# A change to a kernel

A Trainium2 kernel in Tile. Each change is traced through the code before it is run; then its result is given, and at the end why.

## The inputs

From the reference program:

~~~python
D_MODEL = 2048
BATCH = 1
SEQ = 256
DEPTH = 1
CHUNK = 64
Q_BLOCK = 128
ROPE_THETA = 10000.0
EPS = 1e-6
DA_HEADS = 8
DA_HEAD_DIM = 128
DA_V_DIM = 2 * DA_HEAD_DIM
DA_QK_WIDTH = DA_HEADS * 2 * DA_HEAD_DIM
DA_WIDTH = DA_HEADS * DA_V_DIM
RW_HEAD_DIM = 64
RW_HEADS = D_MODEL // RW_HEAD_DIM
RW_WIDTH = RW_HEADS * RW_HEAD_DIM
RW_DECAY_RANK = max(32, int(round(math.sqrt(D_MODEL) * 1.8 / 32)) * 32)
RW_AAA_RANK = max(32, int(round(math.sqrt(D_MODEL) * 1.8 / 32)) * 32)
RW_GATE_RANK = max(32, int(round(0.6 * D_MODEL ** 0.8 / 32)) * 32)
RW_GN_EPS = 1e-5 * RW_HEAD_DIM
RW_TOTAL = 3 * RW_WIDTH + RW_DECAY_RANK + RW_AAA_RANK + RW_GATE_RANK
D_FF = -(-8 * D_MODEL // (3 * 256)) * 256
OFF_DA_Q = 0
OFF_DA_K = OFF_DA_Q + DA_QK_WIDTH
OFF_DA_V = OFF_DA_K + DA_QK_WIDTH
OFF_RW = OFF_DA_V + DA_WIDTH
OFF_GATE = OFF_RW + RW_TOTAL
N_IN = OFF_GATE + 2 * D_MODEL
kernel_name = "hybrid_diffattn_rwkv7_gated_block"
_drawn_inputs = setup_inputs
def setup_inputs(seed: int = 0) -> dict:
    key = jax.random.key(seed)
    ks = jax.random.split(key, 28)
    L = DEPTH
    def nrm(k, shape, scale):
        return jax.random.normal(k, shape, jnp.float32) * scale
    return {
        "x": nrm(ks[0], (BATCH, SEQ, D_MODEL), 1.0),
        "w_in": nrm(ks[1], (L, D_MODEL, N_IN), D_MODEL ** -0.5),
        "b_gate": nrm(ks[2], (L, 2 * D_MODEL), 0.01),
        "g_mix_pre": 1.0 + nrm(ks[3], (L, D_MODEL), 0.05),
        "g_mix_post": 1.0 + nrm(ks[4], (L, D_MODEL), 0.05),
        "g_ffn_pre": 1.0 + nrm(ks[5], (L, D_MODEL), 0.05),
        "g_ffn_post": 1.0 + nrm(ks[6], (L, D_MODEL), 0.05),
        "da_lambda_q": nrm(ks[7], (L, 2, DA_HEAD_DIM), 0.1),
        "da_lambda_k": nrm(ks[8], (L, 2, DA_HEAD_DIM), 0.1),
        "da_subln_g": 1.0 + nrm(ks[9], (L, DA_V_DIM), 0.05),
        "rw_mu": jax.random.uniform(ks[10], (L, RW_TOTAL), jnp.float32),
        "rw_w0": jax.random.uniform(ks[11], (L, RW_WIDTH), jnp.float32, minval=-6.0, maxval=0.0),
        "rw_w_up": nrm(ks[12], (L, RW_DECAY_RANK, RW_WIDTH), 0.5 * RW_DECAY_RANK ** -0.5),
        "rw_a0": nrm(ks[13], (L, RW_WIDTH), 0.1),
        "rw_a_up": nrm(ks[14], (L, RW_AAA_RANK, RW_WIDTH), 0.5 * RW_AAA_RANK ** -0.5),
        "rw_g_up": nrm(ks[15], (L, RW_GATE_RANK, RW_WIDTH), RW_GATE_RANK ** -0.5),
        "rw_k_k": 0.85 + nrm(ks[16], (L, RW_WIDTH), 0.05),
        "rw_k_a": 1.0 + nrm(ks[17], (L, RW_WIDTH), 0.05),
        "rw_r_k": nrm(ks[18], (L, RW_HEADS, RW_HEAD_DIM), 0.1),
        "rw_ln_w": 1.0 + nrm(ks[19], (L, RW_WIDTH), 0.05),
        "rw_ln_b": nrm(ks[20], (L, RW_WIDTH), 0.01),
        "w_branch_a": nrm(ks[21], (L, DA_WIDTH, D_MODEL), DA_WIDTH ** -0.5),
        "w_branch_b": nrm(ks[22], (L, RW_WIDTH, D_MODEL), RW_WIDTH ** -0.5),
        "w_out": nrm(ks[23], (L, D_MODEL, D_MODEL), D_MODEL ** -0.5),
        "w_ffn_in": nrm(ks[24], (L, D_MODEL, 2 * D_FF), D_MODEL ** -0.5),
        "w_ffn_out": nrm(ks[25], (L, D_FF, D_MODEL), D_FF ** -0.5),
    }
def setup_inputs(seed=0):
    import zlib
    import numpy as np
    out = dict(_drawn_inputs(seed))
    spreads = {}
    factors = {'b_gate': 8.0, 'rw_w_up': 4.958, 'rw_a0': 2.768, 'rw_k_k': 3.264, 'rw_ln_b': 8.0}
    for name, (base, spread) in spreads.items():
        noise = np.random.default_rng([zlib.crc32(name.encode()), seed]).standard_normal(out[name].shape)
        drawn = base * np.exp(spread * noise) if base else spread * noise
        out[name] = __import__('jax').numpy.asarray(drawn.astype(out[name].dtype))
    for name, factor in factors.items():
        out[name] = (out[name] * factor).astype(out[name].dtype)
    return out
~~~

## The kernel

This version passes the check below. Parts that the changes do not touch are left out, as marked.

~~~python
import math
from contextlib import ExitStack
import numpy as np
import concourse.bass as bass
import concourse.tile as tile
from concourse import mybir
from concourse._compat import with_exitstack
F32 = mybir.dt.float32
F32R = mybir.dt.float32r
I32 = mybir.dt.int32
AF = mybir.ActivationFunctionType
ALU = mybir.AluOpType
AX = mybir.AxisListType
SGL = 5
WARM0 = 80
WARM1 = 20
WB = 2
YB = 2
GD = 4
STAG = 1.6
ORDER = [0, 1, 100, 2, 3, 101, 4, 5, 102, 6, 7, 103, 8, 9, 104, 10, 11, 105, 12, 13, 14, 15, 106, 107]
PINV, PCH = 0, -10000
P = 128
D = 2048
T = 256
NK = D // P
DFF = 5632
NF = DFF // P
NH = 8
NG = 16
CH = 64
NC = T // CH
KAPPA = math.exp(-0.5)
SCALE = 1.0 / math.sqrt(128.0)
LAMBDA_INIT = 0.8 - 0.6 * math.exp(0.0)
VS = {mybir.EngineType.DVE, mybir.EngineType.Activation}
NEG = float(np.finfo(np.float32).min)
RW_GN_EPS = 1e-5 * 64
EPS = 1e-6
BKC, UVC, ARC, SW = 256, 384, 512, 640
IW = 512
_VEC = [("mu_r", 16), ("mu_k", 16), ("mu_v", 16), ("mu_l", 4), ("w0", 16), ("a0", 16), ("k_k", 16),
        ("k_a", 16), ("r_k", 16), ("ln_w", 16), ("ln_b", 16), ("b_gate", 32), ("g_mix", 16),
        ("g_ffn", 16), ("subln", 2), ("lq", 2), ("lk", 2)]
VOFF, NV = {}, 0
# ... lines 46 to 48 left out
class Stack:
    def __init__(self, first, second, n):
        self.first, self.second, self.n = first, second, n
    def __getitem__(self, key):
        i = key[1]
        t, i = (self.first, i) if i < self.n else (self.second, i - self.n)
        return t[(key[0], i) + tuple(key[2:])]
@with_exitstack
def hybrid_block(ctx: ExitStack, tc: tile.TileContext, io):
    nc = tc.nc
    pool = ctx.enter_context
    const = pool(tc.tile_pool(name="const", bufs=1))
    ring = pool(tc.tile_pool(name="ring", bufs=3))
    dram = pool(tc.tile_pool(name="dram", bufs=1, space=bass.MemoryType.DRAM))
    psum = pool(tc.tile_pool(name="psum", bufs=2, space=bass.MemoryType.PSUM))
    def bank(tag):
        return psum.tile([P, 512], F32, tag=tag, name=tag, bufs={"acc": 3, "mm": 3, "tr": 2}[tag])
    hctx = ExitStack()
    const2 = hctx.enter_context(tc.tile_pool(name="const2", bufs=1, side="right", reuse_waits="tile"))
    cst = const2.tile([P, 4 * P + 3 * T + 2], F32, tag="cst", name="cst")
    bones = cst[:, 0:128]
    ones = cst[:, 128:256]
    gmask = cst[:, 256:384]
    cmat = cst[:, 384:512]
    cosT = cst[:, 512:768]
    sinT = cst[:, 768:1024]
    smask = cst[:, 1024:1280]
    hsel = cst[:, 1280:1282]
    ident = const.tile([P, P], F32, tag="ident", name="ident")
    vec = const.tile([P, NV], F32, tag="vec", name="vec")
    def v(name, i=0, n=1):
        return vec[:, VOFF[name] + i:VOFF[name] + i + n]
    mhalf = const.tile([P, 8], F32, tag="mhalf", name="mhalf")
    nc.gpsimd.memset(mhalf, -0.5)
    warm = const.tile([P, P], mybir.dt.bfloat16, tag="warm", name="warm")
    nc.vector.memset(warm, 1.0)
    def keep_warm(n):
        out = bank("acc")
        for _ in range(n):
            mm = nc.tensor.matmul(out[:, 0:P], lhsT=warm, rhs=warm, start=True, stop=True)
        return mm
    def unit_parts(src):
        raw = ring.tile([P, 1024], F32, tag="raw", name="raw", bufs=4)
        nc.sync.dma_start(out=raw, in_=src)
        hi = ring.tile([P, 1024], F32R, tag="hi", name="hi", bufs=4)
        lo = ring.tile([P, 1024], F32R, tag="lo", name="lo", bufs=4)
        return (hi, lo, lambda: nc.scalar.activation(hi, raw, AF.Copy),
                lambda: nc.vector.tensor_tensor(out=lo, in0=raw, in1=hi.bitcast(F32), op=ALU.subtract))
    def unit(src):
        hi, lo, fill_hi, fill_lo = unit_parts(src)
        with tc.high_priority(offset=3000):
            fill_hi()
            fill_lo()
        return hi, lo
    def step_t(out, hi, lo, kk, xT, k, nk):
        nc.tensor.matmul(out, lhsT=hi[:, kk * P:(kk + 1) * P], rhs=xT[:, k, :], start=(k == 0), stop=False)
        nc.tensor.matmul(out[:, 0:T], lhsT=lo[:, kk * P:(kk + 1) * P], rhs=xT[:, k, 0:T], start=False, stop=(k == nk - 1))
    def total(out):
        t = ring.tile([P, T], F32, tag="sum", name="sum", bufs=4)
        nc.scalar.copy(t, out[:, T:2 * T])
        nc.vector.tensor_tensor(out=t, in0=out[:, 0:T], in1=t, op=ALU.add)
        return t
    def project_t(src, base, xT, nk, tag="acc"):
        out = bank(tag)
        for u in range(nk // 8):
            hi, lo = unit(src[base * (nk // 8) + u])
            for kk in range(8):
                step_t(out, hi, lo, kk, xT, u * 8 + kk, nk)
        return total(out)
    def project_many(src, bases, xT, nk, first=None):
        outs = [bank("acc") for _ in bases]
        for u in range(nk // 8):
            ws = []
            for b in bases:
                ws.append(first.pop(0) if first else unit(src[b * (nk // 8) + u]))
            for kk in range(8):
                for out, (hi, lo) in zip(outs, ws):
                    step_t(out, hi, lo, kk, xT, u * 8 + kk, nk)
        return [total(out) for out in outs]
    def project_rows(outs, src, base, xT, nk, width, banks_shared=False, tail=0):
        per = 1024 // width
        n = nk // per
        def part(u, j, hi, lo):
            for kk in range(per):
                k = u * per + kk
                wh, wl = hi[:, kk * width:(kk + 1) * width], lo[:, kk * width:(kk + 1) * width]
                for jj in j:
                    xh = xT[:, k, jj * P:(jj + 1) * P]
                    xl = xT[:, k, T + jj * P:T + (jj + 1) * P]
                    for i, (x, w) in enumerate(((xh, wh), (xh, wl), (xl, wh))):
                        first = k == 0 and i == 0 and (jj == 0 or not banks_shared)
                        mm = nc.tensor.matmul(outs[jj], lhsT=x, rhs=w, start=first,
                                              stop=(k == nk - 1 and i == 2 and (jj == 1 or not banks_shared)))
            return mm
        held = []
        for u in range(n):
            hi, lo = unit(src[base + u])
            if u < n - tail:
                part(u, (0, 1), hi, lo)
            else:
                held.append((u, hi, lo))
        if tail:
            for u, hi, lo in held:
                mm = part(u, (0,), hi, lo)
            with tc.issue_after(mm.ins):
                for u, hi, lo in held:
                    part(u, (1,), hi, lo)
    def split(dst, src, scale=1.0):
        nc.scalar.activation(dst[:, 0:T], src, AF.Copy, scale=scale)
        nc.vector.scalar_tensor_tensor(out=dst[:, T:2 * T], in0=src, scalar=scale, in1=dst[:, 0:T].bitcast(F32),
                                       op0=ALU.mult, op1=ALU.subtract)
    def product(out, w, parts):
        terms = [t for i, x in parts for t in ((i, x[:, 0:T]), (i, x[:, T:2 * T]), (T + i, x[:, 0:T]))]
        for n, (i, x) in enumerate(terms):
            nc.tensor.matmul(out, lhsT=w[:, i:i + P], rhs=x, start=(n == 0), stop=(n == len(terms) - 1))
    def at(priority):
        return tc.high_priority(offset=tc.cur_priority - priority)
    def rsqrt_heads(small, sq, scale, add, floor, out, n=2):
        sp = bank("mm")
        for j in range(n):
            nc.tensor.matmul(sp[:, 2 * j:2 * j + 2], lhsT=sq[:, j * P:(j + 1) * P], rhs=hsel, start=True, stop=True)
        r = small.tile([P, 2 * n], F32, tag="rs_r", name="rs_r", bufs=2)
        if floor is None:
            nc.vector.tensor_scalar(out=r, in0=sp[:, 0:2 * n], scalar1=scale, scalar2=add, op0=ALU.mult, op1=ALU.add)
        else:
            nc.vector.tensor_scalar(out=r, in0=sp[:, 0:2 * n], scalar1=floor, scalar2=None, op0=ALU.max)
        q = small.tile([P, 2 * n], F32, tag="rs_q", name="rs_q", bufs=2)
        nc.gpsimd.tensor_tensor(out=q, in0=r, in1=mhalf[:, 0:2 * n], op=ALU.pow)
        e = small.tile([P, 2 * n, 64], F32, tag="rs_e", name="rs_e", bufs=4 // n)
        nc.scalar.copy(e, q[:, :, None].to_broadcast([P, 2 * n, 64]))
        for j in range(n):
            nc.tensor.transpose(out=out[:, j * P:(j + 1) * P], in_=e[:, 2 * j:2 * j + 2, :], identity=ident)
    def rstd_of(small, ss, n, eps, width=1):
        r = small.tile([P, width], F32, tag="rstd", name="rstd", bufs=2)
        nc.vector.tensor_scalar(out=r, in0=ss, scalar1=1.0 / n, scalar2=eps, op0=ALU.mult, op1=ALU.add)
        q = small.tile([P, width], F32, tag="rstdq", name="rstdq", bufs=2)
        nc.gpsimd.tensor_tensor(out=q, in0=r, in1=mhalf[:, 0:width], op=ALU.pow)
        return q
    def rstd_sum(small, parts, tag):
        ss = small.tile([P, 1], F32, tag=tag, name=tag, bufs=2)
        nc.vector.tensor_reduce(out=ss, in_=parts, axis=AX.X, op=ALU.add)
        return rstd_of(small, ss, D, EPS)
    class Norm:
        def __init__(self, work, x2, parts, xT, gain):
            self.work, self.x2, self.parts, self.xT, self.gain, self.q = work, x2, parts, xT, gain, {}
            self.xn = work.tile([P, 2, D], F32, tag="xn", name="xn")
        def rstd(self, j):
            self.q[j] = rstd_sum(self.work, self.parts[:, j], "ss")
        def scaled(self, j, i, engine):
            cs = slice(i * T, (i + 1) * T)
            if engine is nc.scalar:
                nc.scalar.activation(self.xn[:, j, cs], self.x2[:, j, cs], AF.Copy, scale=self.q[j])
            else:
                engine.tensor_scalar(out=self.xn[:, j, cs], in0=self.x2[:, j, cs], scalar1=self.q[j], scalar2=None, op0=ALU.mult)
        def out(self, i):
            for k in (2 * i, 2 * i + 1):
                tp = bank("tr" if k % 5 in (1, 3) else "mm")[:, 0:T]
                for j in range(2):
                    nc.tensor.transpose(out=tp[:, j * P:(j + 1) * P], in_=self.xn[:, j, k * P:(k + 1) * P], identity=ident)
                split(self.xT[:, k], tp, scale=v(self.gain, k))
        def finish(self, extra):
            self.scaled(1, 0, nc.vector)
            self.scaled(1, 1, nc.scalar)
            self.scaled(1, 2, nc.vector)
            for i in range(-1, 8):
                if i >= 0:
                    self.out(i)
                for f in extra.get(i, ()):
                    f()
                if 0 <= i and i + 3 < 8:
                    self.scaled(1, i + 3, nc.vector if i % 2 else nc.scalar)
    def post_norm_add(work, src, xT, nk, y, x2, gain, done, between=None, tail=None):
        gb = work.tile([P, D], F32, tag="gb", name="gb")
        nc.scalar.dma_start(out=gb, in_=gain)
        ssl = work.tile([P, 2, 4], F32, tag="ssl", name="ssl")
        slabs = [slice(sl * 512, (sl + 1) * 512) for sl in range(4)]
        def squares(acc, sl, j):
            nc.scalar.activation(y[:, j, slabs[sl]], acc[j], AF.Square, accum_out=ssl[:, j, sl:sl + 1])
        def gained(acc, sl, j):
            nc.vector.tensor_tensor(out=y[:, j, slabs[sl]], in0=acc[j], in1=gb[:, slabs[sl]], op=ALU.mult)
        def add(sl, j, q):
            cs = slabs[sl]
            nc.vector.scalar_tensor_tensor(out=x2[:, j, cs], in0=y[:, j, cs], scalar=q, in1=x2[:, j, cs], op0=ALU.mult, op1=ALU.add)
        for sl in range(4):
            acc = [bank("acc"), bank("acc")]
            project_rows(acc, src, sl * (nk // 2), xT, nk, 512, tail=3 if sl == 3 else 0)
            if sl < 3:
                for j in range(2):
# ... lines 237 to 240 left out
        pre = work.tile([P, 2], F32, tag="pre", name="pre")
        nc.vector.tensor_reduce(out=pre, in_=ssl[:, :, 0:3], axis=AX.X, op=ALU.add)
        nc.vector.tensor_scalar(out=pre, in0=pre, scalar1=1.0 / D, scalar2=EPS, op0=ALU.mult, op1=ALU.add)
        def rstd(j):
            r = work.tile([P, 1], F32, tag="rstd", name="rstd", bufs=2)
            nc.vector.tensor_scalar(out=r, in0=ssl[:, j, 3:4], scalar1=1.0 / D, scalar2=pre[:, j:j + 1], op0=ALU.mult, op1=ALU.add)
            q = work.tile([P, 1], F32, tag="rstdq", name="rstdq", bufs=2)
            nc.gpsimd.tensor_tensor(out=q, in0=r, in1=mhalf[:, 0:1], op=ALU.pow)
            return q
        with tc.high_priority(offset=4000), tc.manual_schedule(engines=VS):
# ... lines 251 to 267 left out
    img = [dram.tile([NC, P, 2, IW], F32, tag=f"img{p}", name=f"img{p}") for p in range(NG // 2)]
    tb_d = [dram.tile([64, CH, P], F32, tag=f"tb{b}", name=f"tb{b}") for b in range(2)]
    oa_d = dram.tile([P, NK, T], F32, tag="oa_d", name="oa_d")
    bv_d = dram.tile([P, NK, T], F32, tag="bv_d", name="bv_d")
    ob_d = dram.tile([P, NK, T], F32, tag="ob_d", name="ob_d")
    pcs = const2.tile([64, NC - 2, NG, 2], F32, tag="pcs", name="pcs")
    sg = const2.tile([P, 2, 2 * T], F32R, tag="sg", name="sg")
    with tc.tile_pool(name="hpool", bufs=1) as hpool:
        hT = hpool.tile([P, NK, 2 * T], F32R, tag="H", name="hT")
        with tc.tile_pool(name="pre", bufs=1) as pre:
            keep_warm(WARM0)
            x_sb = pre.tile([P, 2, D], F32, tag="x", name="x_sb")
            xsq = pre.tile([P, 512], F32, tag="xsq", name="xsq")
            ssl = pre.tile([P, 2, 4], F32, tag="ssp", name="ssp")
# ... lines 282 to 298 left out
        omu = const2.tile([P, 52], F32, tag="omu", name="omu")
        nc.vector.tensor_scalar(out=omu, in0=vec[:, 0:52], scalar1=-1.0, scalar2=1.0, op0=ALU.mult, op1=ALU.add)
        hb = const2.tile([P, 64], F32, tag="hb", name="hb")
        nc.vector.tensor_scalar(out=hb[:, 0:32], in0=v("w0", 0, 32), scalar1=0.5, scalar2=None, op0=ALU.mult)
        nc.vector.tensor_scalar(out=hb[:, 32:64], in0=v("b_gate", 0, 32), scalar1=0.5, scalar2=None, op0=ALU.mult)
        hka = const2.tile([P, 34], F32, tag="hka", name="hka")
# ... lines 305 to 307 left out
        arena = hpool.tile([P, 8192], F32, tag="X", name="arena")
# ... lines 309 to 311 left out
        def inv_load(b):
            for s in range(0, CH, 16):
                for q in range(2):
                    nc.scalar.dma_start(out=lt[q * 64:(q + 1) * 64, s:s + 16], in_=tb_d[b][:, s:s + 16, 0:CH])
        def inv_step(b, s):
            n, m = s // 2 + 1, CH - 1 - s
            tv = tmi[:, 0:n * m].rearrange("p (j t) -> p j t", j=n)
            nc.vector.tensor_tensor(out=tv, in0=xt[:, 0:n, s:s + 1].to_broadcast([P, n, m]),
                                    in1=lt[:, s:s + 1, s + 1:CH].to_broadcast([P, n, m]), op=ALU.mult)
            nc.vector.tensor_tensor(out=xt[:, 0:n, s + 1:CH], in0=xt[:, 0:n, s + 1:CH], in1=tv, op=ALU.add)
        def inv_begin(b):
            nc.gpsimd.memset(xt, 0.0)
            f = xt.rearrange("p a b -> p (a b)")
            nc.gpsimd.memset(f[0:64, 0::CH + 2], 1.0)
            nc.gpsimd.memset(f[64:128, 1::CH + 2], 1.0)
        def inv_store(b):
            for q in range(2):
                nc.scalar.dma_start(out=tb_d[b][:, q:CH:2, 0:CH], in_=xt[q * 64:(q + 1) * 64])
        with tc.tile_pool(name="att", bufs=2) as w2, tc.tile_pool(name="mix1", bufs=2) as w1:
            def tmp(tag, shape=(P, T), bufs=2):
                return w1.tile(list(shape), F32, tag=tag, name=tag, bufs=bufs)
            def shifted(out, ps, i):
                nc.scalar.activation(out, ps, AF.Copy, scale=omu[:, i:i + 1])
                nc.vector.scalar_tensor_tensor(out=out[:, 1:T], in0=ps[:, 0:T - 1], scalar=vec[:, i:i + 1],
                                               in1=out[:, 1:T], op0=ALU.mult, op1=ALU.add)
            tw = w1.tile([P, 2 * T], F32R, tag="tw", name="tw", bufs=1)
            al = w1.tile([P, 2 * T], F32R, tag="al", name="al", bufs=1)
            accs = project_many(io["w_inb"], [48, 49, 50], hT, NK, [w[0:2] for w in first])
            nc.sync.dma_start(out=cst, in_=io["cst"])
            bonesr = w1.tile([P, P], F32R, tag="bonesr", name="bonesr", bufs=1)
# ... lines 342 to 355 left out
            lam = const.tile([P, 3], F32, tag="lam", name="lam")
# ... lines 357 to 359 left out
            lex = const.tile([P, 2], F32, tag="lex", name="lex")
            nc.scalar.activation(lex, lps[:, 0:2], AF.Exp)
            nc.vector.tensor_tensor(out=lam[:, 2:3], in0=lex[:, 1:2], in1=lex[:, 0:1], op=ALU.subtract)
            nlam = const.tile([P, 1], F32, tag="nlam", name="nlam")
            nc.vector.tensor_scalar(out=nlam, in0=lam[:, 2:3], scalar1=-LAMBDA_INIT, scalar2=None, op0=ALU.add)
            def rwkv_prep(g):
# ... lines 366 to 368 left out
                ups = w1.tile([P, 2 * T], F32R, tag="ups", name="ups", bufs=1)
# ... lines 370 to 414 left out
                rk = w1.tile([P, 2 * T], F32R, tag="rk", name="rk", bufs=1)
                split(rk, km)
                bm = bank("mm")
                for i in range(2):
                    nc.tensor.matmul(bm[:, 0:T], lhsT=bonesr, rhs=rk[:, i * T:(i + 1) * T], start=(i == 0), stop=(i == 1))
                bv = tmp("sq")
                nc.vector.tensor_tensor(out=bv, in0=bm[:, 0:T], in1=vv, op=ALU.mult)
                nc.gpsimd.dma_start(out=bv_d[:, g, :], in_=bv)
                nc.gpsimd.memset(stg[0:64, :, UVC:UVC + P], 0.0)
                tv = bank("tr")
                for c in range(NC):
                    nc.tensor.matmul(tv[64:128, c * P:(c + 1) * P], lhsT=vv[:, c * CH:(c + 1) * CH], rhs=cmat, start=True, stop=True)
                nc.scalar.copy(stg[64:128, :, UVC:UVC + P], tv[64:128].rearrange("p (c t) -> p c t", c=NC))
                gp = [bank("mm"), bank("mm")]
                for h in range(2):
                    for c in range(NC):
                        nc.tensor.matmul(gp[h][:, c * P:(c + 1) * P], lhsT=bk[h * 64:(h + 1) * 64, c, :],
                                         rhs=stg[h * 64:(h + 1) * 64, c, ARC:ARC + 2 * CH], start=True, stop=True)
                for h in range(2):
                    nc.vector.tensor_tensor(out=stg[:, :, h * P:(h + 1) * P], in0=gp[h].rearrange("p (c t) -> p c t", c=NC),
                                            in1=gmask[:, None, :].to_broadcast([P, NC, P]), op=ALU.mult)
                tp = bank("tr")
                for c in range(NC):
                    nc.tensor.transpose(out=tp[:, c * P:(c + 1) * P], in_=bkp[:, c, :], identity=ident)
# ... lines 439 to 441 left out
                for h in range(2):
                    nc.scalar.dma_start(out=tb[2 * (g % 2) + h, :, g % 8 // 2], in_=stg[0:64, :, h * P:(h + 1) * P])
                    nc.sync.dma_start(out=im[0:64, :, h * P:(h + 1) * P], in_=stg[h * 64:(h + 1) * 64, :, ARC:ARC + P])
                nc.gpsimd.dma_start(out=im[64:128, :, 0:2 * P], in_=stg[64:128, :, 0:2 * P])
                nc.gpsimd.dma_start(out=im[:, :, BKC:BKC + 2 * P], in_=stg[:, :, BKC:BKC + 2 * P])
            def attention(h):
                def tmp(tag, shape=(P, T), bufs=2):
                    return w2.tile(list(shape), F32, tag=tag, name=tag, bufs=bufs)
                qk = []
                for i in range(4):
                    acc = project_t(io["w_inb"], 52 + 4 * h + i, hT, NK)
                    m1 = tmp("m1")
                    nc.vector.tensor_tensor(out=m1, in0=acc, in1=cosT, op=ALU.mult)
# ... lines 455 to 457 left out
                    t = tmp(f"qk{i}", bufs=1)
                    nc.gpsimd.tensor_tensor(out=t, in0=m1, in1=m2, op=ALU.add)
                    qk.append(t)
                va = bank("acc")
                project_rows([va[:, 0:256], va[:, 256:512]], io["w_inv"], 4 * h, hT, NK, 256, banks_shared=True)
                vs = tmp("vs", (P, 2, 256))
                nc.scalar.copy(vs, va.rearrange("p (j e) -> p j e", j=2))
                ptp = bank("tr")
                for qt in range(2):
                    nk = P * (qt + 1)
                    sb = bank("mm")
                    s = sb.rearrange("p (c k) -> p c k", c=2)[:, :, 0:nk]
                    for c in range(2):
                        nc.tensor.matmul(s[:, c], lhsT=qk[c][:, qt * P:(qt + 1) * P], rhs=qk[2 + c][:, 0:nk], start=True, stop=True)
                    nc.vector.memset(s[0:64, :, nk - 64:nk], NEG)
                    mx = tmp("mx", (P, 2))
                    nc.vector.tensor_reduce(out=mx, in_=s, axis=AX.X, op=ALU.max)
                    nc.vector.tensor_scalar(out=mx, in0=mx, scalar1=-SCALE, scalar2=None, op0=ALU.mult)
                    pe = tmp("pe", (P, 2, 256))
                    z = tmp("z", (P, 2))
                    for c in range(2):
                        nc.scalar.activation(pe[:, c, 0:nk], s[:, c], AF.Exp, scale=SCALE, bias=mx[:, c:c + 1], accum_out=z[:, c:c + 1])
                    nc.vector.reciprocal(z, z)
                    nc.vector.tensor_tensor(out=z[:, 1:2], in0=z[:, 1:2], in1=nlam, op=ALU.mult)
                    nc.scalar.activation(pe[:, 1, 0:nk], pe[:, 1, 0:nk], AF.Copy, scale=z[:, 1:2])
                    nc.vector.scalar_tensor_tensor(out=pe[:, 0, 0:nk], in0=pe[:, 0, 0:nk], scalar=z[:, 0:1], in1=pe[:, 1, 0:nk],
                                                   op0=ALU.mult, op1=ALU.add)
                    for kt in range(qt + 1):
                        nc.tensor.transpose(out=ptp[:, (qt + kt) * P:(qt + kt + 1) * P], in_=pe[:, 0, kt * P:(kt + 1) * P], identity=ident)
                pT = tmp("pT", (P, 3 * P))
                nc.scalar.copy(pT, ptp[:, 0:3 * P])
                ob = bank("mm")
                nc.tensor.matmul(ob[:, 0:256], lhsT=pT[:, 0:P], rhs=vs[:, 0], start=True, stop=True)
                nc.tensor.matmul(ob[:, 256:512], lhsT=pT[:, P:2 * P], rhs=vs[:, 0], start=True, stop=False)
# ... lines 492 to 497 left out
                for j in range(2):
                    nc.scalar.activation(os_[:, j], ob[:, j * 256:(j + 1) * 256], AF.Copy, scale=q[:, j:j + 1])
                tp = bank("tr")
                for f in range(2):
                    for j in range(2):
                        nc.tensor.transpose(out=tp[:, f * T + j * P:f * T + (j + 1) * P], in_=os_[:, j, f * P:(f + 1) * P], identity=ident)
                oT = tmp("oT", (P, 2, T), bufs=1)
                for f in range(2):
                    nc.scalar.activation(oT[:, f], tp[:, f * T:(f + 1) * T], AF.Copy, scale=hka[:, 32 + f:33 + f])
                nc.gpsimd.dma_start(out=oa_d[:, 2 * h:2 * h + 2, :], in_=oT)
            inv_begin(0)
            steps = list(range(CH - 1))
            p_inv = None
            for item in ORDER:
                if item >= 100:
# ... lines 513 to 517 left out
                if g == 7:
                    inv_load(0)
                for s in [steps.pop(0) for _ in range(min(len(steps), 8))] if g >= 8 else []:
                    inv_step(0, s)
            inv_store(0)
        opool = hctx.enter_context(tc.tile_pool(name="opool", bufs=1, side="right", reuse_waits="tile"))
        gts = opool.tile([P, 32, T], F32, tag="gts", name="gts")
        p_mid = tc.cur_priority
        def reload_split(dst, src, n):
            for k in range(0, n, 4):
                raw = ring.tile([P, 1024], F32, tag="raw", name="raw", bufs=4)
                nc.sync.dma_start(out=raw, in_=src[:, k:k + 4, :])
                for kk in range(4):
                    split(dst[:, k + kk], raw[:, kk * T:(kk + 1) * T])
        with at(p_inv + PINV):
            inv_begin(1)
            inv_load(1)
            for s in range(CH - 1):
                inv_step(1, s)
            inv_store(1)
        for j in range(32):
            acc = project_t(io["w_inb"], 84 + j, hT, NK)
            nc.scalar.activation(gts[:, j], acc, AF.Tanh, scale=0.5, bias=hb[:, 32 + j:33 + j])
        oaT = hpool.tile([P, NK, 2 * T], F32R, tag="X", name="oaT")
        with at(p_mid + 1000):
            reload_split(oaT, oa_d, NK)
        for j in range(NK):
            acc = project_t(io["w_ba"], j, oaT, NK)
            nc.vector.scalar_tensor_tensor(out=gts[:, j], in0=gts[:, j], scalar=1.0, in1=acc, op0=ALU.add, op1=ALU.mult)
        obT = hpool.tile([P, NK, 2 * T], F32R, tag="H", name="obT")
        with tc.tile_pool(name="chain", bufs=2, reuse_waits="tile") as cp:
            def chunk(p, c, ck, tb, y, nxt):
                wk, yb = bank("mm"), bank("tr")
                heads = [(g, h, (2 * g + h) * CH) for g in range(2) for h in range(2)]
                for g, h, o in heads:
                    nc.tensor.matmul(wk[0:64, o:o + CH], lhsT=ck[:, g, h * P:h * P + CH],
                                     rhs=ck[:, g, UVC + h * CH:UVC + (h + 1) * CH], start=True, stop=True)
                w = cp.tile([64, 2 * P], F32, tag="w", name="w", bufs=WB)
                nc.scalar.copy(w, wk[0:64, 0:2 * P])
                for g, h, o in heads:
                    nc.tensor.matmul(yb[h * 64:(h + 1) * 64, g * CH:(g + 1) * CH], lhsT=ck[:, g, UVC + h * CH:UVC + (h + 1) * CH],
                                     rhs=ck[:, g, h * P + CH:(h + 1) * P], start=(g == 0), stop=False)
                state = ck[0:64, :, UVC:UVC + P]
                if 0 < c < NC - 1:
                    st = cp.tile([P, 2 * P], F32, tag="st", name="st", bufs=WB)
                    nc.gpsimd.tensor_tensor(out=st[64:128].rearrange("p (g h e) -> p g h e", g=2, h=2),
                                            in0=state.rearrange("p g (h e) -> p g h e", h=2),
                                            in1=pcs[:, c - 1, 2 * p:2 * p + 2, :, None].to_broadcast([64, 2, 2, CH]), op=ALU.mult)
                for g, h, o in heads:
                    nc.tensor.matmul(wk[0:64, 2 * P + o:2 * P + o + CH], lhsT=tb[:, 2 * g + h, 0:CH], rhs=w[:, o:o + CH], start=True, stop=True)
                nc.vector.tensor_copy(state, wk[0:64, 2 * P:4 * P].rearrange("p (g e) -> p g e", g=2))
                if nxt is not None:
                    for g, h, o in heads:
                        nc.tensor.matmul(wk[64:128, o:o + CH], lhsT=ck[:, g, BKC + h * CH:BKC + (h + 1) * CH],
                                         rhs=ck[:, g, UVC + h * CH:UVC + (h + 1) * CH], start=True, stop=True)
                    new, sp = nxt[0:64, :, UVC:UVC + P], wk[64:128, 0:2 * P].rearrange("p (g e) -> p g e", g=2)
                    if c:
                        nc.vector.tensor_tensor(out=new, in0=sp, in1=st[64:128].rearrange("p (g e) -> p g e", g=2), op=ALU.add)
                    else:
                        nc.vector.tensor_copy(new, sp)
                for g, h, o in heads:
                    nc.tensor.matmul(yb[h * 64:(h + 1) * 64, g * CH:(g + 1) * CH], lhsT=ck[0:64, g, UVC + h * CH:UVC + (h + 1) * CH],
                                     rhs=tb[:, 2 * g + h, CH:P], start=False, stop=(g == 1))
                nc.scalar.copy(y[:, :, c * CH:(c + 1) * CH], yb[:, 0:P].rearrange("p (g t) -> p g t", g=2))
            def finish(p, y):
                def tmp(tag, bufs=1):
                    return cp.tile([P, 2, T], F32, tag=tag, name=tag, bufs=bufs)
                yf = y.rearrange("p g t -> p (g t)")
                sq = tmp("ysq")
                nc.scalar.activation(sq, y, AF.Square)
                up = tmp("upg")
                nc.sync.dma_start(out=up, in_=io["up_g"][2 * p:2 * p + 2].rearrange("g p t -> p g t"))
                bv = tmp("bv")
                nc.sync.dma_start(out=bv, in_=bv_d[:, 2 * p:2 * p + 2, :])
                vp, gate = bank("mm"), bank("mm")
                rsqrt_heads(cp, sq.rearrange("p g t -> p (g t)"), 1.0 / 64, RW_GN_EPS, None, vp, 4)
                nc.vector.tensor_tensor(out=yf, in0=yf, in1=vp, op=ALU.mult)
                for g in range(2):
                    ups = cp.tile([P, 2 * T], F32R, tag="ups", name="ups", bufs=1)
                    split(ups, up[:, g])
                    product(gate[:, g * T:(g + 1) * T], ups, [(0, sg[:, 0]), (P, sg[:, 1])])
                    nc.vector.tensor_scalar(out=y[:, g], in0=y[:, g], scalar1=v("ln_w", 2 * p + g), scalar2=v("ln_b", 2 * p + g),
                                            op0=ALU.mult, op1=ALU.add)
                nc.gpsimd.tensor_tensor(out=y, in0=y, in1=bv, op=ALU.add)
                nc.vector.tensor_tensor(out=yf, in0=yf, in1=gate, op=ALU.mult)
                if p < GD:
                    nc.gpsimd.dma_start(out=ob_d[:, 2 * p:2 * p + 2, :], in_=y)
                else:
                    for g in range(2):
                        split(obT[:, 2 * p + g], y[:, g])
            def chain_load(p, c):
                ck = cp.tile([P, 2, IW], F32, tag="ck", name="ck", bufs=SGL)
                nc.gpsimd.dma_start(out=ck, in_=img[p][c])
                tb = cp.tile([64, 4, P], F32, tag="tb", name="tb", bufs=SGL)
                nc.sync.dma_start(out=tb, in_=tb_d[p // 4].rearrange("(p c h) s t -> p c s h t", c=NC, h=4)[p % 4, c])
                return ck, tb
            with at(p_mid + PCH):
                ys, cks = {}, {}
                for _, p, c in sorted((p * STAG + c, p, c) for p in range(NG // 2) for c in range(NC)):
                    if c == 0:
                        ys[p] = cp.tile([P, 2, T], F32, tag="y", name="y", bufs=YB)
                        cks[p] = chain_load(p, 0)
                    nxt = chain_load(p, c + 1) if c < NC - 1 else None
                    chunk(p, c, *cks[p], ys[p], nxt and nxt[0])
                    cks[p] = nxt
                    if c == NC - 1:
                        finish(p, ys[p])
        mixT = hpool.tile([P, NK, 2 * T], F32R, tag="X", name="mixT")
        with tc.tile_pool(name="mrg", bufs=2) as mp:
            reload_split(obT, ob_d, 2 * GD)
            accs = project_many(io["w_bb"], [0, 1, 2], obT, NK)
            for j in range(NK):
                acc = accs[j] if j < 3 else project_t(io["w_bb"], j, obT, NK, "mm" if j == 3 else "acc")
                t = mp.tile([P, T], F32, tag="mg", name="mg")
                nc.vector.scalar_tensor_tensor(out=t, in0=gts[:, 16 + j], scalar=1.0, in1=acc, op0=ALU.add, op1=ALU.mult)
                nc.vector.tensor_tensor(out=t, in0=t, in1=gts[:, j], op=ALU.add)
                split(mixT[:, j], t, scale=0.5)
        hctx.close()
        xpool = hctx.enter_context(tc.tile_pool(name="xpool", bufs=1, side="right", reuse_waits="tile"))
        x2 = xpool.tile([P, 2, D], F32, tag="x2", name="x2")
        with tc.tile_pool(name="outp", bufs=1) as wp:
            for j in range(2):
                nc.scalar.dma_start(out=x2[:, j], in_=io["x"][j * P:(j + 1) * P, :])
            y = wp.tile([P, 2, D], F32, tag="yy", name="yy")
            h2T = hpool.tile([P, NK, 2 * T], F32R, tag="H", name="h2T")
            ss2 = wp.tile([P, 2, 4], F32, tag="ss2", name="ss2")
            def summed(j, sl, cs):
                nc.scalar.activation(y[:, j, cs], x2[:, j, cs], AF.Square, accum_out=ss2[:, j, sl:sl + 1])
            norm = Norm(wp, x2, ss2, h2T, "g_ffn")
            first = []
            def prepare_first():
                first.append(unit(io["w_f1"][0]))
                first.extend(unit_parts(io["w_f1"][i]) for i in (2, 4, 1))
                def between():
                    norm.rstd(0)
                    first[1][2]()
                    norm.scaled(0, 0, nc.scalar)
                    norm.scaled(0, 1, nc.scalar)
                return between
            def tail():
                for i in (2, 3):
                    norm.scaled(0, i, nc.vector)
                norm.rstd(1)
                for i in (4, 5):
                    norm.scaled(0, i, nc.vector)
                first[2][2]()
                for i in (6, 7):
                    norm.scaled(0, i, nc.scalar)
                norm.finish({-1: [first[1][3]], 1: [first[2][3]], 4: [first[3][2]], 5: [first[3][3]]})
            post_norm_add(wp, io["w_out"], mixT, NK, y, x2, io["gp_mix"], summed, prepare_first, tail)
        with tc.tile_pool(name="ffn", bufs=1) as fp:
            f0 = hpool.tile([P, NK, 2 * T], F32R, tag="X", name="f0")
            f1 = fp.tile([P, NF - NK, 2 * T], F32R, tag="f1", name="f1")
            fT = Stack(f0, f1, NK)
            accs = project_many(io["w_f1"], [0, 1, 2], h2T, NK, [w[0:2] for w in first])
            for j in range(NF):
                a1 = accs[2 * j] if j < 2 else project_t(io["w_f1"], 2 * j, h2T, NK)
                a2 = accs[1] if j < 1 else project_t(io["w_f1"], 2 * j + 1, h2T, NK, "mm" if j == 1 else "acc")
                t = fp.tile([P, T], F32, tag="sl", name="sl", bufs=2)
                nc.scalar.activation(t, a1, AF.Tanh, scale=0.5)
                nc.vector.scalar_tensor_tensor(out=t, in0=t, scalar=1.0, in1=a1, op0=ALU.add, op1=ALU.mult)
                nc.vector.tensor_tensor(out=t, in0=t, in1=a2, op=ALU.mult)
                split(fT[:, j], t, scale=0.5)
            yo = hpool.tile([P, 2, D], F32, tag="H", name="yo")
            def store(j, sl, cs):
                q = nc.sync if sl % 2 else nc.scalar
                q.dma_start(out=io["out"][j * P:(j + 1) * P, cs], in_=x2[:, j, cs])
            post_norm_add(fp, io["w_f2"], fT, NF, yo, x2, io["gp_ffn"], store)
        hctx.close()
def _units_t(w):
    k, n = w.shape
    return w.reshape(k // 1024, 8, P, n // P, P).transpose(3, 0, 2, 1, 4).reshape(-1, P, 1024)
def _units_rows(w, width):
    k, n = w.shape
    per = 1024 // width
    return w.reshape(k // (per * P), per, P, n // width, width).transpose(3, 0, 2, 1, 4).reshape(-1, P, 1024)
def _constants():
    s = np.arange(CH)
    strict = (s[:, None] < s[None, :]).astype(np.float32)
    incl = (s[:, None] <= s[None, :]).astype(np.float32)
    half = np.concatenate([strict, incl], axis=1)
    gmask = np.concatenate([half, half], axis=0)
    bones = np.kron(np.eye(2, dtype=np.float32), np.ones((64, 64), np.float32))
    f = np.float32
    inv = (f(10000.0) ** (-np.arange(64, dtype=f) / f(64))).astype(f)
    ang = np.arange(T, dtype=f)[None, :] * inv[:, None]
    cos, sin = np.cos(ang).astype(f), np.sin(ang).astype(f)
    smask = np.ones((P, T), f)
    smask[:, ::CH] = 0
    return np.ascontiguousarray(np.concatenate(
        [bones, np.ones((P, P), f), gmask, np.eye(P, dtype=f) - bones / f(64), np.concatenate([cos, cos]),
         np.concatenate([sin, -sin]), smask, bones[:, ::64]], axis=1))
def prepare(x, w_in, b_gate, g_mix_pre, g_mix_post, g_ffn_pre, g_ffn_post, da_lambda_q, da_lambda_k, da_subln_g,
# ... lines 711 to 713 left out
    w = np.asarray(w_in)[0]
    rw, gate = 3 * 2048, 3 * 2048 + 3 * 2048 + 448
    z = lambda *s: np.zeros(s, np.float32)
    lo = rw + 3 * 2048
    low = np.concatenate([w[:, lo:lo + 96], z(D, 32), w[:, lo + 96:lo + 192], z(D, 32), w[:, lo + 192:lo + 448]], axis=1)
    cols = []
    for g in range(NG):
        cols += [w[:, rw + i * 2048 + g * P:rw + i * 2048 + (g + 1) * P] for i in range(3)]
    cols.append(low)
    for h in range(NH):
        cols += [w[:, h * 256:(h + 1) * 256], w[:, 2048 + h * 256:2048 + (h + 1) * 256]]
    cols.append(w[:, gate:gate + 4096])
    fm = lambda t: np.asarray(t).reshape(-1, P).T
    mu = np.asarray(rw_mu)[0]
    mul = np.concatenate([mu[6144:6240], z(32), mu[6240:6336], z(32), mu[6336:6592]])
# ... lines 729 to 735 left out
    wf = np.concatenate([wf[:, :DFF].reshape(D, NF, 1, P), wf[:, DFF:].reshape(D, NF, 1, P)], axis=2).reshape(D, 2 * DFF)
    bc = lambda t: a(np.broadcast_to(np.asarray(t)[0][None, :], (P, D)))
    return {
        "x": a(np.asarray(x)[0]),
        "ident": np.eye(P, dtype=np.float32),
        "cst": _constants(),
        "vec": a(vec),
        "w_inb": a(_units_t(np.concatenate(cols, axis=1))),
        "w_inv": a(_units_rows(w[:, 4096:6144], 256)),
        "up_wa": a(np.concatenate([wu, au], axis=2).transpose(1, 0, 2)),
        "up_g": a(gu.transpose(2, 1, 0, 3).reshape(NG, P, 2 * P)),
        "w_ba": a(_units_t(np.asarray(w_branch_a)[0])),
        "w_bb": a(_units_t(np.asarray(w_branch_b)[0])),
# ... lines 749 to 754 left out
def kernel(**inputs):
    import concourse.bacc as bacc
    from concourse.bass_utils import run_bass_kernel_spmd
    arrays = prepare(**inputs)
    nc = bacc.Bacc("TRN2", target_bir_lowering=False, num_devices=1)
    io = {n: nc.dram_tensor(n, t.shape, mybir.dt.from_np(t.dtype), kind="ExternalInput").ap() for n, t in arrays.items()}
    io["out"] = nc.dram_tensor("out", (T, D), F32, kind="ExternalOutput").ap()
    with tile.TileContext(nc, schedule_with_timeline_sim=True) as tc:
        hybrid_block(tc, io)
    r = run_bass_kernel_spmd(nc, [arrays], core_ids=[0])
    return r.results[0]["out"].reshape(1, T, D)
~~~

## The check

Each version is built for the chip and then run in the instruction-level simulator with its race detector on. The run must end, and the outputs must be finite and agree with the reference within bounds. A version can fail by a data race, a semaphore race, a deadlock, NaN or inf, wrong values, a read of memory that it has not written, or a refusal by the build. The simulator fills memory that was never written with NaN and refuses most reads of bytes that still belong to an earlier tile. Tile gives a tile its slot at its first write; tiles of one tag take their slots in the order in which the code first writes them, while other ready work may be reordered; a deadlock over slots is found when the kernel is built.

## Change 1, to the kernel above

~~~diff
--- before.py
+++ after.py
@@ -14,6 +14,8 @@
 SGL = 5
 WARM0 = 80
 WARM1 = 20
+PSUB = 16
+ZC = 1
 WB = 2
 YB = 2
 GD = 4
@@ -87,15 +89,15 @@
         for _ in range(n):
             mm = nc.tensor.matmul(out[:, 0:P], lhsT=warm, rhs=warm, start=True, stop=True)
         return mm
-    def unit_parts(src):
+    def unit_parts(src, sub=None):
         raw = ring.tile([P, 1024], F32, tag="raw", name="raw", bufs=4)
         nc.sync.dma_start(out=raw, in_=src)
         hi = ring.tile([P, 1024], F32R, tag="hi", name="hi", bufs=4)
         lo = ring.tile([P, 1024], F32R, tag="lo", name="lo", bufs=4)
         return (hi, lo, lambda: nc.scalar.activation(hi, raw, AF.Copy),
-                lambda: nc.vector.tensor_tensor(out=lo, in0=raw, in1=hi.bitcast(F32), op=ALU.subtract))
-    def unit(src):
-        hi, lo, fill_hi, fill_lo = unit_parts(src)
+                lambda: (sub or nc.vector).tensor_tensor(out=lo, in0=raw, in1=hi.bitcast(F32), op=ALU.subtract))
+    def unit(src, sub=None):
+        hi, lo, fill_hi, fill_lo = unit_parts(src, sub)
         with tc.high_priority(offset=3000):
             fill_hi()
             fill_lo()
@@ -108,10 +110,10 @@
         nc.scalar.copy(t, out[:, T:2 * T])
         nc.vector.tensor_tensor(out=t, in0=out[:, 0:T], in1=t, op=ALU.add)
         return t
-    def project_t(src, base, xT, nk, tag="acc"):
+    def project_t(src, base, xT, nk, tag="acc", subs=()):
         out = bank(tag)
         for u in range(nk // 8):
-            hi, lo = unit(src[base * (nk // 8) + u])
+            hi, lo = unit(src[base * (nk // 8) + u], nc.gpsimd if u in subs else None)
             for kk in range(8):
                 step_t(out, hi, lo, kk, xT, u * 8 + kk, nk)
         return total(out)
@@ -536,7 +538,7 @@
                 inv_step(1, s)
             inv_store(1)
         for j in range(32):
-            acc = project_t(io["w_inb"], 84 + j, hT, NK)
+            acc = project_t(io["w_inb"], 84 + j, hT, NK, subs=(1,) if j < PSUB else ())
             nc.scalar.activation(gts[:, j], acc, AF.Tanh, scale=0.5, bias=hb[:, 32 + j:33 + j])
         oaT = hpool.tile([P, NK, 2 * T], F32R, tag="X", name="oaT")
         with at(p_mid + 1000):
@@ -579,27 +581,30 @@
                     nc.tensor.matmul(yb[h * 64:(h + 1) * 64, g * CH:(g + 1) * CH], lhsT=ck[0:64, g, UVC + h * CH:UVC + (h + 1) * CH],
                                      rhs=tb[:, 2 * g + h, CH:P], start=False, stop=(g == 1))
                 nc.scalar.copy(y[:, :, c * CH:(c + 1) * CH], yb[:, 0:P].rearrange("p (g t) -> p g t", g=2))
-            def finish(p, y):
-                def tmp(tag, bufs=1):
-                    return cp.tile([P, 2, T], F32, tag=tag, name=tag, bufs=bufs)
+            def tmp(tag):
+                return cp.tile([P, 2, T], F32, tag=tag, name=tag, bufs=1)
+            def gains(p):
+                z0, z1 = tmp("z0"), tmp("z1")
+                nc.sync.dma_start(out=z1, in_=io["up_g"][2 * p:2 * p + 2].rearrange("g p t -> p g t"))
+                nc.sync.dma_start(out=z0, in_=bv_d[:, 2 * p:2 * p + 2, :])
+                gate = bank("mm")
+                for g in range(2):
+                    ups = cp.tile([P, 2 * T], F32R, tag="ups", name="ups", bufs=1)
+                    split(ups, z1[:, g])
+                    product(gate[:, g * T:(g + 1) * T], ups, [(0, sg[:, 0]), (P, sg[:, 1])])
+                    gt = gate[:, g * T:(g + 1) * T]
+                    nc.scalar.activation(z1[:, g], gt, AF.Copy, scale=v("ln_w", 2 * p + g))
+                    nc.vector.scalar_tensor_tensor(out=z0[:, g], in0=z0[:, g], scalar=v("ln_b", 2 * p + g), in1=gt, op0=ALU.add, op1=ALU.mult)
+                return z0, z1
+            def finish(p, y, z0, z1):
                 yf = y.rearrange("p g t -> p (g t)")
                 sq = tmp("ysq")
                 nc.scalar.activation(sq, y, AF.Square)
-                up = tmp("upg")
-                nc.sync.dma_start(out=up, in_=io["up_g"][2 * p:2 * p + 2].rearrange("g p t -> p g t"))
-                bv = tmp("bv")
-                nc.sync.dma_start(out=bv, in_=bv_d[:, 2 * p:2 * p + 2, :])
-                vp, gate = bank("mm"), bank("mm")
+                vp = bank("mm")
                 rsqrt_heads(cp, sq.rearrange("p g t -> p (g t)"), 1.0 / 64, RW_GN_EPS, None, vp, 4)
                 nc.vector.tensor_tensor(out=yf, in0=yf, in1=vp, op=ALU.mult)
-                for g in range(2):
-                    ups = cp.tile([P, 2 * T], F32R, tag="ups", name="ups", bufs=1)
-                    split(ups, up[:, g])
-                    product(gate[:, g * T:(g + 1) * T], ups, [(0, sg[:, 0]), (P, sg[:, 1])])
-                    nc.vector.tensor_scalar(out=y[:, g], in0=y[:, g], scalar1=v("ln_w", 2 * p + g), scalar2=v("ln_b", 2 * p + g),
-                                            op0=ALU.mult, op1=ALU.add)
-                nc.gpsimd.tensor_tensor(out=y, in0=y, in1=bv, op=ALU.add)
-                nc.vector.tensor_tensor(out=yf, in0=yf, in1=gate, op=ALU.mult)
+                nc.vector.tensor_tensor(out=yf, in0=yf, in1=z1.rearrange("p g t -> p (g t)"), op=ALU.mult)
+                nc.vector.tensor_tensor(out=yf, in0=yf, in1=z0.rearrange("p g t -> p (g t)"), op=ALU.add)
                 if p < GD:
                     nc.gpsimd.dma_start(out=ob_d[:, 2 * p:2 * p + 2, :], in_=y)
                 else:
@@ -612,7 +617,7 @@
                 nc.sync.dma_start(out=tb, in_=tb_d[p // 4].rearrange("(p c h) s t -> p c s h t", c=NC, h=4)[p % 4, c])
                 return ck, tb
             with at(p_mid + PCH):
-                ys, cks = {}, {}
+                ys, cks, zs = {}, {}, {}
                 for _, p, c in sorted((p * STAG + c, p, c) for p in range(NG // 2) for c in range(NC)):
                     if c == 0:
                         ys[p] = cp.tile([P, 2, T], F32, tag="y", name="y", bufs=YB)
@@ -620,8 +625,10 @@
                     nxt = chain_load(p, c + 1) if c < NC - 1 else None
                     chunk(p, c, *cks[p], ys[p], nxt and nxt[0])
                     cks[p] = nxt
+                    if c == ZC:
+                        zs[p] = gains(p)
                     if c == NC - 1:
-                        finish(p, ys[p])
+                        finish(p, ys[p], *zs[p])
         mixT = hpool.tile([P, NK, 2 * T], F32R, tag="X", name="mixT")
         with tc.tile_pool(name="mrg", bufs=2) as mp:
             reload_split(obT, ob_d, 2 * GD)
~~~

### Trace

1. The hunks, in order.
 - Constants: `PSUB = 16`, `ZC = 1`.
 - `unit_parts`/`unit`: a `sub` engine for the subtract that fills ring tag `lo`.
 - `project_t`: `subs` picks which unit index u uses `nc.gpsimd`.
 - Gate loop `for j in range(32)`: `subs=(1,)` for j < 16.
 - Chain pool: `tmp` moves out of `finish`, always bufs=1. Tags `upg` and `bv` go, and `z0` and `z1` come, each [P, 2, 256] F32. New `gains(p)` takes one `mm` bank and the `ups` tile. `finish` takes one `mm` bank instead of two.
 - Chain loop: dict `zs`, with `gains(p)` called after `chunk(p, 1)` and `finish(p, ys[p], *zs[p])` after `chunk(p, 3)`.

2. The subtract on GpSimd. The line is `(sub or nc.vector).tensor_tensor(out=lo, in0=raw, in1=hi.bitcast(F32), op=ALU.subtract)`. All three operands are ring tiles in SBUF, so the PSUM ban that the Trainium skill states for GpSimd (PSUM page) is not touched. The shapes are [P, 1024] in all three. Does the lambda bind the right engine? `sub` is the parameter of that call of `unit_parts`, so each lambda has its own. With nk = 16 the loop has u = 0, 1. u = 0 passes None and takes `nc.vector`; u = 1 takes GpSimd for j = 0..15. The callers in `project_many` and `project_rows` pass nothing and keep Vector. `fill_hi` still precedes `fill_lo` in the code, and the read of `hi` is a tracked dependency. F32R rounding of a difference is the same kind of write as before. GpSimd elementwise calls on F32 tiles already stand in the kernel, though none printed writes F32R; nothing printed settles a refusal of that.

3. The algebra. Before: y1 = y·vp, then y1·ln_w + ln_b, plus bv, times gate. After: `z1 = gt * ln_w`, `z0 = (z0 + ln_b) * gt`, then y·vp·z1 + z0. Expanded, (y·vp·ln_w + ln_b + bv)·gate equals this. `z0` holds bv from `bv_d[:, 2 * p:2 * p + 2, :]`, and `z1` holds `up_g` until it is overwritten. Is `z1[:, g]` overwritten too early? `split(ups, z1[:, g])` reads it twice and comes first; the overwrite by `nc.scalar.activation(z1[:, g], gt, ...)` also depends on `gt`, which depends on `ups`. For g = 1 the slice is disjoint. The values agree up to rounding.

4. Operand legality in `gains`. The Scalar activation reads `gt` in PSUM with a [P, 1] scale, writing SBUF. The Vector `scalar_tensor_tensor` has `z0[:, g]` in SBUF and `gt` in PSUM, only one PSUM tensor input. The bank `gate` is [P, 512]; g = 0 fills columns 0..255 with a complete group (6 matmuls, start at n = 0), and g = 1 fills 256..511. The second start clears bits and not data, per the Trainium skill's PSUM page, and the first group is already finished. Scalar and Vector both read the bank, which Tile serializes between engines. In `finish`, `z1` and `z0` are both SBUF operands.

5. Space. `upg` and `bv` were 2 × 256 × 4 = 2048 bytes per partition each, at bufs=1. `z0` and `z1` are the same size and number. `ysq` stays. Growth is zero. The question left is lifetime: the old pair lived inside one `finish`, while the new pair lives from c = 1 to c = 3.

6. Order of the chain, from `sorted((p * STAG + c, p, c) ...)` with STAG = 1.6:
 - 0: (0,0)
 - 1: (0,1), then `gains(0)`
 - 1.6: (1,0)
 - 2: (0,2)
 - 2.6: (1,1), then `gains(1)`
 - 3: (0,3), then `finish(0)`
 - 3.2: (2,0)
 - 3.6: (1,2)
 - 4.2: (2,1), then `gains(2)`
 - 4.6: (1,3), then `finish(1)`.
 A middle trip, p = 4: `gains(4)` at 7.4 and `finish(3)` at 7.8. Last: `gains(7)` at 12.2, `finish(6)` at 12.6. Every `gains(p+1)` is traced 0.4 before `finish(p)`. Two pairs (z0, z1) are therefore alive at once, against one slot per tag.

7. Does one slot merely delay p = 1, or does it close a cycle? `z1(1)`'s first write is its `dma_start`. It needs the slot of `z1(0)`, whose last reader is `in1=z1.rearrange(...)` in `finish(0)`. `finish(0)` does not read anything of `gains(1)`, so on these tags alone the scheduler could hold the DMA back and run `chunk(0,3)` and `finish(0)` first. The shared tags must be examined.

8. Shared tag `mm` (3 banks). In the code, `gains(1)` takes `gate = bank("mm")`, first written by the first matmul of `product`. After it, `chunk(0,3)` takes `wk, yb = bank("mm"), bank("tr")`, and its first matmuls write `wk`. Tiles of one tag are first written in code order, so `wk(0,3)` cannot be written before `gate(1)` is. The chain for `gate(1)`:
 - the matmul reads `ups` as `lhsT`;
 - `ups` is written by `split(ups, z1[:, g])`;
 - that reads `z1(1)`, filled by the DMA that waits for `z1(0)`'s slot;
 - `z1(0)` is released by `finish(0)`.
 
9. Does `finish(0)` really need `wk(0,3)`? `nc.vector.tensor_tensor(out=yf, in0=yf, in1=vp, ...)` covers all of y, and `sq` squares all of it. Columns 192..255 of `y(0)` come from `nc.scalar.copy(y[:, :, c * CH:...], yb[...])` at c = 3. The closing matmuls of that `yb` read `ck[0:64, g, UVC...]`, the `state`, written by `tensor_copy(state, wk[0:64, 2 * P:4 * P]...)`. So yes: `wk(0,3)` → state → `yb` → y → `finish(0)` → release of `z1(0)` → `z1(1)` → `ups` → `gate(1)` → `wk(0,3)`. The ring is closed. A further link is that `vp = bank("mm")` of `finish(0)` also comes after `gate(1)` in the tag. Three banks instead of one do not help, since the blockage is the order of first writes, not a shortage of banks.

10. Could the priority block break it? `with at(p_mid + PCH)` covers the whole loop and shifts priority only. It gives `z1` no second slot and does not change the tag order. `reuse_waits="tile"` concerns the pool's reuse of space and does not add slots within a tag. The old code had no such ring, since `upg` and `bv` were filled and last read within one `finish`.

11. Remaining places. The SBUF tag `ups` has one slot and its users follow the `gains` order without crossing. `zs[p]` is set at c = 1 before use at c = 3. `bv_d` is read earlier than before, yet its writers lie in `rwkv_prep`, traced before the chain, and the DRAM tile is tracked.

12. Weighing. The values, the space and the access ranges come out sound. The F32R output on GpSimd is a small open refusal. The slot cycle of steps 6 to 9 is met at the first overlap, p = 0 against p = 1, on every schedule that keeps the first-write order of a tag. The forecast is a deadlock over slots, found when the kernel is built.

Verdict before the run: it deadlocks (chance of passing: 5 in 100).

### Result

The version deadlocked.

~~~text
DeadlockException: Deadlock detected!
Tile z1_10624 (needed by I-10625, InstDMACopy from kernel.py::588) is waiting for a slot of tag 'z1' (without tag= or offset=, a tile's tag is its name) of pool 'chain' (bufs=1); all of that tag's slots are held by z1_10495.
Tile z0_10623 (needed by I-10626, InstDMACopy from kernel.py::589) is waiting for a slot of tag 'z0' (without tag= or offset=, a tile's tag is its name) of pool 'chain' (bufs=1); all of that tag's slots are held by z0_10494.
Tile tb_10765 (needed by I-10766, InstDMACopy from kernel.py::617) is waiting for a slot of tag 'tb' (without tag= or offset=, a tile's tag is its name) of pool 'chain' (bufs=5); all of that tag's slots are held by tb_10559, tb_10592, tb_10697, tb_10701, tb_10732.
Tile ck_10763 (needed by I-10764, InstDMACopy from kernel.py::615) is waiting for a slot of tag 'ck' (without tag= or offset=, a tile's tag is its name) of pool 'chain' (bufs=5); all of that tag's slots are held by ck_10557, ck_10590, ck_10695, ck_10699, ck_10730.
Tile tr_10735 (needed by I-10742, InstMatmult from kernel.py::560) is waiting for a slot of tag 'tr' (without tag= or offset=, a tile's tag is its name) of pool 'psum' (bufs=2); all of that tag's slots are held by tr_10651, tr_10704.
If the tiles on a line above must be live at the same time, raise bufs= for their tag or give some of them another tag.
  line 769, in kernel: with tile.TileContext(nc, schedule_with_timeline_sim=True) as tc:
~~~

## Why change 1 failed

Another version passed the same check. Against the failing version:

~~~diff
--- before.py
+++ after.py
@@ -15,7 +15,7 @@
 WARM0 = 80
 WARM1 = 20
 PSUB = 16
-ZC = 1
+ZC = 2
 WB = 2
 YB = 2
 GD = 4
~~~

With `ZC = 1`, `gains(p)` runs at p·1.6 + 1 and `finish(p)`, the last reader of its `z0` and `z1`, at p·1.6 + 3. That span of 2 exceeds `STAG = 1.6`, so `gains(1)` (2.6) precedes `finish(0)` (3) while `tmp` gives each tag `bufs=1`. The message shows this: z1_10624 and z0_10623 wait for z1_10495 and z0_10494.

The wait becomes a ring through tag `mm`. `gate` of `gains(1)` is first written by `product`, from `ups`, split from the new `z1`. `wk` of `chunk(0,3)` follows it in code order, so it cannot be written first. Without `wk` there is no `state`, no last part of `y(0)`, no `finish(0)` and no release. The deciding rule, first writes of a tag in code order, comes from the stated check. The message does not name `mm`, so this link is likely, not shown.

The lines on `tb`, `ck` and `tr` fit as consequences: tr_10651 is likely the `yb` of `chunk(0,3)`, started but unable to finish.

`ZC = 2` makes the span 1, below 1.6: `gains(1)` moves to 3.6, after `finish(0)` at 3, and `gains(7)` to 13.2, after `finish(6)` at 12.6. That cures the ring. The earlier passing kernel filled and last read `upg` and `bv` inside one `finish`.

On a chip. The build stops while the instructions are being ordered, so no program exists and nothing reaches a chip.

The trace in hindsight. Steps 6 to 9 decided it: the overlap of 2.6 before 3, one slot per tag, and the `mm` order that closes the ring. The recounted times 7.4, 7.8, 12.2 and 12.6 hold. The message confirms the `z0` and `z1` waits; the `mm` link stays an inference.

Step 1 is false in "`finish` takes one `mm` bank instead of two": `rsqrt_heads` also takes `sp = bank("mm")`, so the count is two instead of three. The ring is unaffected.

The open doubt in step 2, GpSimd writing an F32R `lo`, is settled for the build and the simulator: the passing version keeps `PSUB = 16`. No second fault was found. No verdict step rested on left-out lines.

To carry over. When a tile's fill is moved ahead of its last use in a staggered loop, compare that span with the stagger and the tag's `bufs`; if two instances overlap, check whether a shared tag's first-write order puts the release behind the waiting fill.
